# A change to a kernel

A Trainium2 kernel in Tile for eight cores. Each change is traced through the code before it is run; then its result is given, and at the end why.

## The inputs

From the reference program:

~~~python
D_MODEL = 1024
BATCH = 1
SEQ = 512
DEPTH = 1
GRID_W = 64
CTX_LEN = 256
N_MIXERS = 2
RMS_EPS = 1e-6
HG_HEADS = 8
HG_KDIM = D_MODEL // HG_HEADS
HG_VDIM = D_MODEL // HG_HEADS
HG_CHUNK = 64
N_HG = (DEPTH + N_MIXERS - 1) // N_MIXERS
S5_GROUP = 16
S5_GROUPS = D_MODEL // S5_GROUP
S5_STATE = 64
S5_EIG_MAX = -1e-4
S5_DT_MIN = 1e-3
S5_DT_MAX = 1e-1
N_S5 = DEPTH // N_MIXERS
N_EXPERTS = 32
TOP_K = 4
D_FF = D_MODEL
SWIGLU_ALPHA = 1.702
SWIGLU_LIMIT = 7.0
MOE_BLOCK = 128
kernel_name = "hybrid_hgrn2_s5_moe_prefix_dit"
F32 = jnp.float32
_drawn_inputs = setup_float32
def setup_float32(seed: int = 0) -> dict:
    key = jax.random.key(0)
    keys = iter(jax.random.split(key, 40))
    def normal(shape, scale):
        return jax.random.normal(next(keys), shape, F32) * scale
    def gain(shape):
        return 1.0 + normal(shape, 0.02)
    d, g, p, gc = D_MODEL, S5_GROUPS, S5_STATE, S5_GROUP
    n_idx = jnp.arange(p, dtype=F32)
    return {
        "x": normal((BATCH, SEQ, d), 1.0),
        "c": normal((BATCH, d), 1.0),
        "ctx": normal((BATCH, CTX_LEN, d), 1.0),
        "c_ctx": normal((d,), 1.0),
        "mod_w": normal((DEPTH, d, 6 * d), d ** -0.5),
        "mod_b": normal((DEPTH, 6 * d), 0.02),
        "norm1_g": gain((DEPTH, d)),
        "norm2_g": gain((DEPTH, d)),
        "hg_w_in": normal((N_HG, d, 5 * d), d ** -0.5),
        "hg_lb_logits": normal((N_HG + 1, 2, d), 0.1),
        "hg_norm_g": gain((N_HG, d)),
        "hg_w_out": normal((N_HG, d, d), d ** -0.5),
        "s5_a_re": -0.5 + normal((N_S5, 2, g, p), 0.01),
        "s5_a_im": math.pi * n_idx + normal((N_S5, 2, g, p), 0.01),
        "s5_log_dt": jax.random.uniform(next(keys), (N_S5, 2, g), F32, math.log(S5_DT_MIN), math.log(S5_DT_MAX)),
        "s5_b_re": normal((N_S5, g, p, gc), (2 * gc) ** -0.5),
        "s5_b_im": normal((N_S5, g, p, gc), (2 * gc) ** -0.5),
        "s5_c_re": normal((N_S5, 2, g, gc, p), p ** -0.5),
        "s5_c_im": normal((N_S5, 2, g, gc, p), p ** -0.5),
        "s5_d": normal((N_S5, d), 1.0),
        "s5_w_glu": normal((N_S5, d, 2 * d), d ** -0.5),
        "s5_b_glu": normal((N_S5, 2 * d), 0.02),
        "router_w": normal((DEPTH, d, N_EXPERTS), d ** -0.5),
        "router_b": normal((DEPTH, N_EXPERTS), 0.01),
        "moe_w1": normal((DEPTH, N_EXPERTS, d, 2 * D_FF), d ** -0.5),
        "moe_b1": normal((DEPTH, N_EXPERTS, 2 * D_FF), 0.02),
        "moe_w2": normal((DEPTH, N_EXPERTS, D_FF, d), D_FF ** -0.5),
        "moe_b2": normal((DEPTH, N_EXPERTS, d), 0.02),
        "final_g": gain((d,)),
    }
def setup_float32(seed=0):
    import zlib
    import numpy as np
    out = dict(_drawn_inputs(seed))
    spreads = {}
    factors = {'ctx': 3.467,
     'hg_lb_logits': 5.943,
     'router_b': 2.955,
     'moe_b1': 6.654,
     'moe_b2': 8.0,
     'final_g': 2.726}
    for name, (base, spread) in spreads.items():
        noise = np.random.default_rng([zlib.crc32(name.encode()), seed]).standard_normal(out[name].shape)
        drawn = base * np.exp(spread * noise) if base else spread * noise
        out[name] = jnp.asarray(drawn.astype(out[name].dtype))
    for name, factor in factors.items():
        out[name] = (out[name] * factor).astype(out[name].dtype)
    return out
def setup_inputs():
    return {k: jnp.asarray(v).astype(jnp.bfloat16) for k, v in setup_float32(0).items()}
~~~

## The kernel

This version passes the check below. Parts that the changes do not touch are left out, as marked.

~~~python
from concourse import mybir
import concourse.bass as bass
BF = mybir.dt.bfloat16
F32 = mybir.dt.float32
I32 = mybir.dt.int32
ALU = mybir.AluOpType
ACT = mybir.ActivationFunctionType
AX = mybir.AxisListType
ET = mybir.EngineType
G8 = [list(range(8))]
EPS = 1e-6
def input_shard_spec():
    ab = ("core_a", "core_b")
    abh = ("core_a", "core_b", "hbm")
    return {
        "mod_w": (None, None, abh),
        "mod_b": (None, abh),
        "moe_w1": (None, ab, None, None),
        "moe_b1": (None, ab, None),
        "moe_w2": (None, ab, "hbm", None),
    }
def kernel(tc, ins, outs):
    nc = tc.nc
    V, S, P, T = nc.vector, nc.scalar, nc.gpsimd, nc.tensor
    pid = nc.partition_id()
    half = pid % 2
    ftab = nc.dram_tensor("ftab", [512, 1024], BF, kind="Internal")
    ytab = nc.dram_tensor("ytab", [640, 1024], BF, kind="Internal")
    def coll(dst, src, **kw):
        with tc.collective(replica_groups=G8, shared_outs=[dst], sems=1) as cc:
            inc = cc.remote_dma_broadcast_einops(dst, src, remote_sem=cc.sems[0], **kw)
            cc.wait_inc(cc.sems[0], inc, acquire=[dst])
    def bc(ap, shape):
        return ap.to_broadcast(shape)
    with tc.sbuf_pool(name="const", bufs=1) as cp, \
# ... lines 36 to 38 left out
        def ps(dt=F32):
            return pp.tile([128, 512 if dt == F32 else 1024], dt, name="ps", tag="ps")
        W1, W2 = {}, {}
        def alloc_expert(e, pool):
            W1[e] = pool.tile([128, 8, 2, 512], BF, name=f"w1_{e}", tag="w1")
            W2[e] = pool.tile([128, 4, 1024], BF, name=f"w2_{e}", tag="w2")
        def load_pieces(e, i0=0, i1=12):
            src = ins["moe_w1"][0, e].rearrange("(k p) (g c) -> p k g c", p=128, g=2)
            src2 = ins["moe_w2"][0, e].rearrange("(k p) n -> p k n", p=128)
            for i in range(i0, i1):
                if i < 8:
                    k, g = (i % 4) * 2, i // 4
                    nc.sync.dma_start(out=W1[e][:, k:k + 2, g, :],
                                      in_=src[:, k:k + 2, g, bass.ds(half * 512, 512)])
                else:
                    nc.sync.dma_start(out=W2[e][:, i - 8, :], in_=src2[:, i - 8, :])
        def load_expert(e, pool):
            alloc_expert(e, pool)
            load_pieces(e)
        ones_m = cp.tile([128, 128], BF, name="ones_m")
        V.memset(ones_m[:], 1.0)
        ident = cp.tile([128, 128], BF, name="ident")
        P.affine_select(out=ident[:], in_=ones_m[:], pattern=[[-1, 128]], compare_op=ALU.is_equal,
                        fill=0.0, base=0, channel_multiplier=1)
        epsc = cp.tile([128, 1], F32, name="epsc")
        V.memset(epsc[:], EPS)
        vec = cp.tile([128, 51], F32, name="vec")
        n1g, n2g, fg, hng = vec[:, 16:24], vec[:, 24:32], vec[:, 32:40], vec[:, 40:41]
        mods = cp.tile([128, 8, 12], F32, name="mods")
        modv = mods[:].rearrange("p r (j a) -> p (r j) a", a=2)
        sh1, sc1, g1 = modv[:, 0:8], modv[:, 8:16], modv[:, 16:24, 0]
        sh2, sc2, g2 = modv[:, 24:32, 0], modv[:, 32:40, 0], modv[:, 40:48, 0]
        hT = cp.tile([128, 8, 64], F32, name="hT")
        s2 = cp.tile([128, 8], F32, name="s2")
        oa = cp.tile([128, 8, 64], BF, name="oa")
        with tc.sbuf_pool(name="front", bufs=1) as fp:
            NV = 51
            stg = fp.tile([NV, 128], BF, name="stg")
            r8 = lambda ap: ap.rearrange("(k p) -> k p", p=128)
            nc.scalar.dma_start(out=stg[0:8, :], in_=r8(ins["c"][0]))
            nc.scalar.dma_start(out=stg[8:16, :], in_=r8(ins["c_ctx"][:]))
            nc.scalar.dma_start(out=stg[45:51, :], in_=r8(ins["mod_b"][0]))
            nc.scalar.dma_start(out=stg[16:24, :], in_=r8(ins["norm1_g"][0]))
            nc.scalar.dma_start(out=stg[24:32, :], in_=r8(ins["norm2_g"][0]))
            nc.scalar.dma_start(out=stg[32:40, :], in_=r8(ins["final_g"][:]))
            nc.sync.dma_start(out=stg[40:41, :], in_=ins["hg_norm_g"][:, bass.ds(pid * 128, 128)])
            nc.sync.dma_start(out=stg[41:45, :],
                              in_=ins["hg_lb_logits"][:, :, bass.ds(pid * 128, 128)].rearrange("l d c -> (l d) c"))
            modw = fp.tile([128, 8, 768], BF, name="modw", tag="modw")
            mws = ins["mod_w"][0].rearrange("(k p) n -> p k n", p=128)
            for k in range(0, 8, 2):
                nc.sync.dma_start(out=modw[:, k:k + 2, :], in_=mws[:, k:k + 2, :])
            xr = fp.tile([128, 6, 1024], BF, name="xr", tag="xr")
            xs = ins["x"][0].rearrange("(t p) d -> p t d", p=128)
            cs = ins["ctx"][0].rearrange("(t p) d -> p t d", p=128)
            for t in range(4):
                nc.sync.dma_start(out=xr[:, t, :], in_=xs[:, t, :])
            for t in range(2):
                nc.sync.dma_start(out=xr[:, 4 + t, :], in_=cs[:, t, :])
            win = fp.tile([128, 8, 5, 128], BF, name="win")
            wis = ins["hg_w_in"][0].rearrange("(k p) (g c) -> p k g c", p=128, g=5)
            GO = (2, 3, 1, 0, 4)
            for i, g in enumerate(GO):
                nc.sync.dma_start(out=win[:, :, i, :], in_=wis[:, :, g, bass.ds(pid * 128, 128)])
            xo = fp.tile([64, 1024], BF, name="xo")
            nc.sync.dma_start(out=xo[:], in_=ins["x"][0, bass.ds(pid * 64, 64), :])
            wout = fp.tile([128, 8, 1024], BF, name="wout")
            wos = ins["hg_w_out"][0].rearrange("(h p) n -> p h n", p=128)
            for h in range(0, 8, 2):
                nc.sync.dma_start(out=wout[:, h:h + 2, :], in_=wos[:, h:h + 2, :])
            rwb = cp.tile([128, 8, 32], BF, name="rwb")
            nc.sync.dma_start(out=rwb[:], in_=ins["router_w"][0].rearrange("(k p) e -> p k e", p=128))
            rbb = cp.tile([64, 32], BF, name="rbb")
            nc.sync.dma_start(out=rbb[:], in_=ins["router_b"][0:1, :].to_broadcast([64, 32]))
            b2 = cp.tile([32, 1024], BF, name="b2")
            nc.sync.dma_start(out=b2[:], in_=ins["moe_b2"][0])
            b1t = cp.tile([128, 2, 512], BF, name="b1t")
            P.memset(b1t[:], 0.0)
            for g in range(2):
                nc.sync.dma_start(out=b1t[0:8, g, :],
                                  in_=ins["moe_b1"][0].rearrange("e (g x) -> e g x", g=2)[:, g, bass.ds(half * 512, 512)])
            zt = cp.tile([128, 1024], BF, name="zt")
            P.memset(zt[:], 0.0)
            nc.sync.dma_start(out=ytab[:].rearrange("(q t) c -> q t c", t=5),
                              in_=bc(zt[:].rearrange("p (o c) -> p o c", o=1), [128, 5, 1024]))
            for e in range(2):
                load_expert(e, wpa)
            alloc_expert(2, wpa)
            S.preload_act_table_set("natural_log_exp_and_others")
            vps = ps(BF)
            T.transpose(vps[:, 0:NV], stg[:], ident[0:NV, 0:NV])
            V.tensor_copy(vec[:], vps[:, 0:NV])
            def sigmoid(dst, zc, tmp):
                S.activation(tmp, zc, ACT.Exp, scale=-1.0)
                S.activation(tmp, tmp, ACT.Ln, bias=1.0)
                S.activation(dst, tmp, ACT.Exp, scale=-1.0)
            cc_ = fp.tile([128, 16], F32, name="cc_")
            V.tensor_scalar(out=cc_[:], in0=vec[:, 0:16], scalar1=-80.0, scalar2=None, op0=ALU.max)
            sg_c = fp.tile([128, 16], F32, name="sg_c")
            sigmoid(sg_c[:], cc_[:], cc_[:])
            lbm = fp.tile([128, 2], F32, name="lbm")
            V.tensor_tensor(out=lbm[:], in0=vec[:, 41:43], in1=vec[:, 43:45], op=ALU.max)
            lbe = fp.tile([128, 2, 2], F32, name="lbe")
            V.tensor_tensor(out=lbe[:], in0=vec[:, 41:45].rearrange("p (l d) -> p l d", d=2),
                            in1=bc(lbm[:].rearrange("p (o d) -> p o d", o=1), [128, 2, 2]), op=ALU.subtract)
            S.activation(lbe[:], lbe[:], ACT.Exp)
            sc_b = fp.tile([128, 4, 8], BF, name="sc_b")
# ... lines 146 to 149 left out
            lbs = fp.tile([128, 2], F32, name="lbs")
            V.tensor_tensor(out=lbs[:], in0=lbe[:, 0], in1=lbe[:, 1], op=ALU.add)
            V.reciprocal(lbs[:], lbs[:])
            omb = fp.tile([128, 2], F32, name="omb")
            V.tensor_tensor(out=omb[:], in0=lbe[:, 1], in1=lbs[:], op=ALU.mult)
            lb = fp.tile([128, 2], F32, name="lb")
            V.tensor_tensor(out=lb[:], in0=lbe[:, 0], in1=lbs[:], op=ALU.mult)
            nomb = fp.tile([128, 2], F32, name="nomb")
# ... lines 158 to 163 left out
            mod_mine = fp.tile([128, 6, 2], F32, name="mod_mine")
# ... lines 165 to 169 left out
            xT = fp.tile([128, 8, 768], BF, name="xT")
            ssq = fp.tile([128, 6], F32, name="ssq")
            rst = fp.tile([128, 6], F32, name="rst")
            for t in range(6):
                junk = fp.tile([128, 1024], BF, name="junk", tag="sqx")
# ... lines 175 to 186 left out
            s1 = fp.tile([128, 8, 2], F32, name="s1")
# ... lines 188 to 190 left out
            wl = fp.tile([128, 8, 5, 128], BF, name="wl", tag="modw")
            wc = fp.tile([128, 8, 3, 128], BF, name="wc")
            def scale_w(a, b_):
                for k in range(8):
                    V.tensor_scalar(out=wl[:, k, a:b_, :], in0=win[:, k, a:b_, :], scalar1=s1[:, k, 0:1], scalar2=None,
                                    op0=ALU.mult)
                c_ = min(b_, 3)
                for k in range(8):
                    S.activation(wc[:, k, a:c_, :], win[:, k, a:c_, :], ACT.Copy, scale=s1[:, k, 1:2])
            scale_w(0, 2)
            shb = fp.tile([128, 8, 2, 2], BF, name="shb")
            V.tensor_copy(shb[:, :, 0, :], sh1)
            V.tensor_tensor(out=shb[:, :, 1, :], in0=sh1, in1=shb[:, :, 0, :], op=ALU.subtract)
            bia = fp.tile([128, 5, 2], F32, name="bia")
            def bias_of(g0, g1_):
                bps = ps()
                for g in range(g0, g1_):
                    for k in range(8):
                        T.matmul(bps[:, (g - g0) * 4:(g - g0) * 4 + 4], lhsT=win[:, k, g, :],
                                 rhs=shb[:, k].rearrange("p a b -> p (a b)"), start=(k == 0), stop=(k == 7))
                bpv = bps[:, 0:(g1_ - g0) * 4].rearrange("p (g a b) -> p g a b", a=2, b=2)
                V.tensor_copy(bia[:, g0:g1_], bpv[:, :, 0])
                V.tensor_tensor(out=bia[:, g0:g1_], in0=bia[:, g0:g1_], in1=bpv[:, :, 1], op=ALU.add)
            def proj(g, lo, hi):
                p = ps()
                w = wl if lo < 512 else wc
                for k in range(8):
                    T.matmul(p[:, 0:hi - lo], lhsT=w[:, k, g, :], rhs=xT[:, k, lo:hi], start=(k == 0), stop=(k == 7))
                return p
            def clampz(dst, p, g, a, n):
                V.tensor_scalar(out=dst, in0=p[:, 0:n], scalar1=bia[:, g, a:a + 1], scalar2=-80.0, op0=ALU.add, op1=ALU.max)
            zc = [fp.tile([128, 768], F32, name=f"zc{d}") for d in range(2)]
            zq = fp.tile([128, 512], F32, name="zq", tag="zq")
            zg = fp.tile([128, 512], F32, name="zg")
            sgm = [fp.tile([128, 768], F32, name=f"sgm{d}") for d in range(2)]
            lf = zc
            kk = [fp.tile([128, 768], BF, name=f"kk{d}") for d in range(2)]
            qp = [fp.tile([128, 512], BF, name=f"qp{d}") for d in range(2)]
            kp = [fp.tile([128, 768], BF, name=f"kp{d}") for d in range(2)]
            kpT = [fp.tile([128, 6, 128], BF, name=f"kpT{d}") for d in range(2)]
            Aall = [fp.tile([128, 12], F32, name=f"A{d}") for d in range(2)]
            at = [fp.tile([128, 12], F32, name=f"at{d}") for d in range(2)]
            ee = [fp.tile([128, 768], BF, name=f"ee{d}") for d in range(2)]
            eq = [fp.tile([128, 512], BF, name=f"eq{d}") for d in range(2)]
            orders = [[8, 9, 10, 11] + list(range(8)), [11, 10, 9, 8] + list(range(7, -1, -1))]
            bdl = fp.tile([128, 4, 768], F32, name="bdl", tag="xr")
            ref, lst = (31, 32), (63, 0)
            smask = [fp.tile([128, 12, 64], BF, name=f"smask{d}") for d in range(2)]
# ... lines 239 to 242 left out
            cmask = fp.tile([128, 2, 4, 64], BF, name="cmask")
# ... lines 244 to 250 left out
            def gate_act(d):
                sigmoid(sgm[d][:], zc[d][:], zc[d][:])
                S.activation(lf[d][:], sgm[d][:], ACT.Ln, scale=omb[:, d:d + 1], bias=lb[:, d:d + 1])
                P.tensor_scalar(out=kk[d][:], in0=sgm[d][:], scalar1=nomb[:, d:d + 1], scalar2=omb[:, d:d + 1],
                                op0=ALU.mult, op1=ALU.add)
            def bview(d):
                return bdl[:, d * 2, :].rearrange("p (c t) -> p c t", t=64)
            def dview(d):
                return bdl[:, d * 2 + 1, :].rearrange("p (c t) -> p c t", t=64)
            def scan(d):
                bf_, sm = bdl[:, d * 2, :], smask[d][:].rearrange("p c t -> p (c t)")
                if d == 0:
                    V.tensor_tensor_scan(bf_, sm, lf[d][:], 0.0, ALU.mult, ALU.add)
                else:
                    V.tensor_tensor_scan(bf_[:, ::-1], sm[:, ::-1], lf[d][:, ::-1], 0.0, ALU.mult, ALU.add)
            def delta(d):
                V.tensor_tensor(out=dview(d), in0=bview(d), in1=bc(bview(d)[:, :, ref[d]:ref[d] + 1], [128, 12, 64]),
                                op=ALU.subtract)
                S.activation(ee[d][:], bdl[:, d * 2 + 1, :], ACT.Exp, scale=-1.0)
                S.activation(eq[d][:], bdl[:, d * 2 + 1, 0:512], ACT.Exp)
            def chunk_decay(d):
                def setA(dst, src, n):
                    V.tensor_tensor(out=at[d][:, dst:dst + n], in0=bview(d)[:, dst:dst + n, ref[d]],
                                    in1=dview(d)[:, src:src + n, lst[d]], op=ALU.add)
# ... lines 275 to 283 left out
            def kprime(d):
                V.tensor_tensor(out=kp[d][:], in0=kk[d][:], in1=ee[d][:], op=ALU.mult)
                tp = ps(BF)
                for t in range(6):
                    T.transpose(tp[:, t * 128:(t + 1) * 128], kp[d][:, t * 128:(t + 1) * 128], ident[:])
                S.activation(kpT[d][:].rearrange("p t c -> p (t c)"), tp[:, 0:768], ACT.Copy)
# ... lines 290 to 306 left out
            sq_ = fp.tile([128, 512], F32, name="sq_", tag="sqx")
            sigmoid(sq_[:], zq[:], sq_[:])
            vv = fp.tile([128, 6, 128], BF, name="vv")
# ... lines 310 to 317 left out
            vb = fp.tile([128, 2, 128], F32, name="vb")
            vbp = ps()
            identf = fp.tile([128, 128], F32, name="identf")
            P.tensor_copy(identf[:], ident[:])
            onesf = fp.tile([128, 128], F32, name="onesf")
            P.memset(onesf[:], 1.0)
            for a in range(2):
                dg = fp.tile([128, 128], F32, name="dg", tag="dg", bufs=2)
# ... lines 326 to 334 left out
            qs = fp.tile([128, 512], BF, name="qs")
# ... lines 336 to 345 left out
            def Uap(d, c):
                hh = c % 2
                if c >= 8:
                    i = d * 2 + (c - 8) // 2
                    return ucx[hh][:, i * 128:(i + 1) * 128]
                return ul[d][hh][:, (c // 2) * 128:(c // 2 + 1) * 128]
# ... lines 352 to 363 left out
            X = [[fp.tile([128, 128], F32, name=f"X{d}{i}") for i in range(2)] for d in range(2)]
            Tst = [fp.tile([128, 8, 128], BF, name=f"T{d}") for d in range(2)]
            scs = fp.tile([128, 2, 4, 64], BF, name="scs")
            for i in range(12):
                for d in range(2):
                    c = orders[d][i]
                    A = Aall[d][:, c:c + 1]
# ... lines 371 to 391 left out
            for i in range(8):
                for d in range(2):
                    c = i if d == 0 else 7 - i
                    hh = c % 2
                    T.matmul(op_[hh][:, (c // 2) * 64:(c // 2) * 64 + 64], lhsT=Tst[d][:, c, :],
                             rhs=qp[d][:, c * 64:(c + 1) * 64], start=False, stop=(i >= 4), skip_group_check=True)
            sgg = fp.tile([128, 512], F32, name="sgg", tag="sqx")
            sigmoid(sgg[:], zg[:], sgg[:])
            gs = zg
            P.tensor_tensor(out=gs[:], in0=zg[:], in1=sgg[:], op=ALU.mult)
            o_sb = fp.tile([128, 4, 2, 64], F32, name="o_sb", tag="zq")
            osq = fp.tile([128, 4, 2, 64], BF, name="osq", tag="osq")
            for hh in range(2):
                src = op_[hh][:, 0:256].rearrange("p (c t) -> p c t", t=64)
                S.activation(osq[:, :, hh, :], src, ACT.Square)
                V.scalar_tensor_tensor(out=o_sb[:, :, hh, :], in0=src, scalar=hng,
                                       in1=gs[:].rearrange("p (c h t) -> p c h t", h=2, t=64)[:, :, hh, :],
                                       op0=ALU.mult, op1=ALU.mult)
            msp = ps()
            T.matmul(msp[:], lhsT=ones_m[:], rhs=osq[:].rearrange("p c h t -> p (c h t)"), start=True, stop=True)
            lno = fp.tile([128, 512], F32, name="lno", tag="sqx")
            S.activation(lno[:], msp[:], ACT.Ln, scale=1.0 / 128, bias=epsc[:])
            S.activation(lno[:], lno[:], ACT.Exp, scale=-0.5)
            og = fp.tile([128, 512], BF, name="og", tag="osq")
            V.tensor_tensor(out=og[:], in0=o_sb[:].rearrange("p c h t -> p (c h t)"), in1=lno[:], op=ALU.mult)
            coll(oa[:], og[:], rearrange="R p (S s) -> S p R s")
            V.tensor_copy(W1[2][0:1, 0, 0, 0:1], oa[0:1, 0, 0:1])
            load_pieces(2, 0, 6)
            yp = ps()
            for m in range(8):
                for h in range(8):
                    T.matmul(yp[:, m * 64:(m + 1) * 64], lhsT=wout[:, h, m * 128:(m + 1) * 128], rhs=oa[:, h, :],
                             start=(h == 0), stop=(h == 7))
        k1b = lambda ap: bc(ap.rearrange("p (k o) -> p k o", o=1), [128, 8, 64])
        tk = lambda ap: bc(ap.rearrange("p (o s) -> p o s", o=1), [128, 8, 64])
        with tc.sbuf_pool(name="wB", bufs=3) as wpb, tc.sbuf_pool(name="mid", bufs=1) as mp, \
                tc.sbuf_pool(name="moe", bufs=1) as xp:
            tri = mp.tile([128, 128], BF, name="tri")
            P.affine_select(out=tri[:], in_=ones_m[:], pattern=[[1, 128]], compare_op=ALU.is_gt,
                            fill=0.0, base=0, channel_multiplier=-1)
            iod = mp.tile([128, 256], BF, name="iod")
            P.iota(iod[:], pattern=[[1, 256]], base=0, channel_multiplier=0, allow_small_or_imprecise_dtypes=True)
            sel = mp.tile([128, 8, 16], BF, name="sel")
            P.memset(sel[:], 1.0)
            for r in range(8):
                P.affine_select(out=sel[:, r, :], in_=sel[:, r, :], pattern=[[-1, 16]], compare_op=ALU.is_equal,
                                fill=0.0, base=-16 * r, channel_multiplier=1)
            sel16 = mp.tile([128, 16], BF, name="sel16")
            V.tensor_reduce(out=sel16[:], in_=sel[:].rearrange("p r u -> p u r"), axis=AX.X, op=ALU.max)
            sele = mp.tile([128, 8, 128], BF, name="sele")
            P.memset(sele[:], 1.0)
            P.affine_select(out=sele[:], in_=sele[:], pattern=[[-1, 8], [0, 128]], compare_op=ALU.is_equal,
                            fill=0.0, base=0, channel_multiplier=1)
            rc = mp.tile([128, 4, 8, 5], BF, name="rc")
            P.iota(rc[:, :, :, 0], pattern=[[0, 4], [0, 8]], base=0, channel_multiplier=4,
                   allow_small_or_imprecise_dtypes=True)
            P.iota(rc[:, :, :, 1], pattern=[[1, 4], [0, 8]], base=0, channel_multiplier=0,
                   allow_small_or_imprecise_dtypes=True)
            P.memset(rc[:, :, :, 2], 1.0)
            basep = mp.tile([128, 1], F32, name="basep")
            P.iota(basep[:], pattern=[[0, 1]], base=512, channel_multiplier=1, allow_small_or_imprecise_dtypes=True)
            negm = mp.tile([128, 1], F32, name="negm")
            P.iota(negm[:], pattern=[[0, 1]], base=-512, channel_multiplier=-1, allow_small_or_imprecise_dtypes=True)
            rwf = mp.tile([128, 8, 32], F32, name="rwf")
            P.tensor_copy(rwf[:], rwb[:])
            V.scalar_tensor_tensor(out=s2[:], in0=sc2, scalar=1.0, in1=n2g, op0=ALU.add, op1=ALU.mult)
            yt = mp.tile([128, 8, 64], F32, name="yt")
            V.tensor_tensor(out=yt[:], in0=yp[:].rearrange("p (k s) -> p k s", s=64), in1=k1b(g1), op=ALU.mult)
            V.tensor_tensor(out=hT[:], in0=hT[:], in1=yt[:], op=ALU.add)
            def rms_T(src, nm):
                sq = mp.tile([128, 8, 64], BF, name=nm + "sq", tag="rmsq")
                S.activation(sq[:], src, ACT.Square)
                p = ps()
                for k in range(8):
                    T.matmul(p[:, 0:64], lhsT=ones_m[:], rhs=sq[:, k, :], start=(k == 0), stop=(k == 7))
                r = mp.tile([128, 64], F32, name=nm + "r")
                S.activation(r[:], p[:, 0:64], ACT.Ln, scale=1.0 / 1024, bias=epsc[:])
                S.activation(r[:], r[:], ACT.Exp, scale=-0.5)
                return r
            r2 = rms_T(hT[:], "r2")
            fT = mp.tile([128, 8, 64], F32, name="fT")
            V.tensor_tensor(out=fT[:], in0=hT[:], in1=k1b(s2[:]), op=ALU.mult)
            V.tensor_tensor(out=fT[:], in0=fT[:], in1=tk(r2[:]), op=ALU.mult)
            V.tensor_tensor(out=fT[:], in0=fT[:], in1=k1b(sh2), op=ALU.add)
            fTb = mp.tile([128, 8, 64], BF, name="fTb")
            S.activation(fTb[:], fT[:], ACT.Copy)
# ... lines 478 to 481 left out
            for k in range(8):
                T.transpose(ftp[0:64, k * 128:(k + 1) * 128], fTb[:, k, :], ident[:])
            ftok = mp.tile([64, 1024], BF, name="ftok")
            V.tensor_copy(ftok[:], ftp[0:64, :])
            coll(ftab[:].rearrange("(r s) c -> r s c", r=8), ftok[:], repeat="R s c -> S R s c")
            lg = mp.tile([64, 32], F32, name="lg")
            V.tensor_tensor(out=lg[:], in0=lp[0:64, 0:32], in1=rbb[:], op=ALU.add)
            mx = mp.tile([64, 8], F32, name="mx")
            V.max(mx[:], lg[:])
            nmx = mp.tile([64, 1], F32, name="nmx")
            V.tensor_scalar(out=nmx[:], in0=mx[:, 0:1], scalar1=-1.0, scalar2=None, op0=ALU.mult)
            ex = mp.tile([64, 32], F32, name="ex")
            S.activation(ex[:], lg[:], ACT.Exp, bias=nmx[:])
            S.preload_act_table_set("sigmoid_and_others")
            exm = mp.tile([64, 32], F32, name="exm")
            V.scalar_tensor_tensor(out=exm[:], in0=lg[:], scalar=mx[:, 3:4], in1=ex[:], op0=ALU.is_ge, op1=ALU.mult)
            es = mp.tile([64, 1], F32, name="es")
            V.tensor_reduce(out=es[:], in_=exm[:], axis=AX.X, op=ALU.add)
            V.reciprocal(es[:], es[:])
            wd = mp.tile([64, 4, 2, 8], F32, name="wd")
            V.tensor_scalar(out=wd[:], in0=bc(exm[:].rearrange("p (g o e) -> p g o e", o=1, e=8), [64, 4, 2, 8]),
                            scalar1=es[:], scalar2=None, op0=ALU.mult)
            wo = mp.tile([128, 4, 8], F32, name="wo")
            coll(wo[:], wd[:].rearrange("p g d e -> p (g d e)"), rearrange="R (u t) (S e) -> S (R u) t e",
                 sizes=dict(t=4))
            M = mp.tile([128, 4, 8], F32, name="M")
            V.tensor_scalar(out=M[:], in0=wo[:], scalar1=0.0, scalar2=None, op0=ALU.is_gt)
            pre = mp.tile([128, 5, 8], F32, name="pre")
            V.memset(pre[:, 0], 0.0)
            for t in range(4):
                V.tensor_tensor(out=pre[:, t + 1], in0=pre[:, t], in1=M[:, t], op=ALU.add)
            totb = mp.tile([128, 8], BF, name="totb")
            V.tensor_copy(totb[:], pre[:, 4])
            cps = ps()
            T.matmul(cps[:, 0:8], lhsT=tri[:], rhs=totb[:], start=True, stop=True)
            T.matmul(cps[:, 8:16], lhsT=ones_m[:], rhs=totb[:], start=True, stop=True)
            pos = mp.tile([128, 4, 8], F32, name="pos")
            V.tensor_tensor(out=pos[:], in0=pre[:, 0:4], in1=bc(cps[:, 0:8].rearrange("p (o e) -> p o e", o=1), [128, 4, 8]),
                            op=ALU.add)
            V.scalar_tensor_tensor(out=pos[:], in0=pos[:], scalar=1.0, in1=M[:], op0=ALU.add, op1=ALU.mult)
            V.tensor_scalar(out=pos[:], in0=pos[:], scalar1=-1.0, scalar2=None, op0=ALU.add)
            V.tensor_copy(rc[:, :, :, 3], wo[:])
            V.tensor_tensor(out=rc[:, :, :, 4], in0=wo[:], in1=rc[:, :, :, 3], op=ALU.subtract)
            cnt = mp.tile([1, 8], I32, name="cnt")
            V.tensor_copy(cnt[:], cps[0:1, 8:16])
            gix, six, wsx = {}, {}, {}
            FIX = [None]
            def xt_(shape, dt, name, tag, bufs):
                d = FIX[0]
                if d is None:
                    return xp.tile(shape, dt, name=name, tag=tag, bufs=bufs)
                if name not in d:
                    d[name] = xp.tile(shape, dt, name=name, tag=tag + "x", bufs=1)
                return d[name]
            def ps_(nm, dt=F32):
                d = FIX[0]
                if d is None:
                    return ps(dt)
                if nm not in d:
                    d[nm] = ps(dt)
                return d[nm]
            def mkidx(es_, c0, nc_, tag):
                n = len(es_)
                w = 128 * nc_
                ip = ps_("hp0")
                if c0:
                    pc = xt_([128, 4, n], F32, "pc", "pc", 1)
                    V.tensor_scalar(out=pc[:], in0=pos[:, :, es_[0]:es_[0] + n], scalar1=-128.0 * c0, scalar2=None,
                                    op0=ALU.add)
                else:
                    pc = pos[:, :, es_[0]:es_[0] + n]
                for i, e in enumerate(es_):
                    Pd = xt_([128, 4, w], BF, "Pd%d" % nc_, "Pd%d" % nc_, 2)
                    for t in range(4):
                        V.tensor_scalar(out=Pd[:, t, :], in0=iod[:, 0:w],
                                        scalar1=pc[:, t, i:i + 1], scalar2=None, op0=ALU.is_equal)
                    for c in range(nc_):
                        o = (c * n + i) * 5
                        for t in range(4):
                            T.matmul(ip[:, o:o + 5], lhsT=Pd[:, t, c * 128:c * 128 + 128], rhs=rc[:, t, e, :],
                                     start=(t == 0), stop=(t == 3))
                m = n * nc_
                iv = xt_([128, m, 5], F32, "iv", "iv" + tag, 1)
                V.tensor_copy(iv[:].rearrange("p n f -> p (n f)"), ip[:, 0:m * 5])
                t2 = xt_([128, m], F32, "t2", "t2" + tag, 1)
                V.tensor_tensor(out=t2[:], in0=iv[:, :, 0], in1=iv[:, :, 1], op=ALU.add)
                gi = xt_([128, m], I32, "gi", "gi" + tag, 1)
                V.tensor_copy(gi[:], t2[:])
                V.scalar_tensor_tensor(out=t2[:], in0=iv[:, :, 2], scalar=negm[:], in1=t2[:], op0=ALU.mult, op1=ALU.add)
                si = xt_([128, m], I32, "si", "si" + tag, 1)
                V.tensor_scalar(out=si[:], in0=t2[:], scalar1=basep[:], scalar2=None, op0=ALU.add)
                ws = xt_([128, m], F32, "ws", "ws" + tag, 1)
                V.tensor_tensor(out=ws[:], in0=iv[:, :, 3], in1=iv[:, :, 4], op=ALU.add)
                for c in range(nc_):
                    for i, e in enumerate(es_):
                        j = c * n + i
                        gix[e, c0 + c], six[e, c0 + c], wsx[e, c0 + c] = gi[:, j:j + 1], si[:, j:j + 1], ws[:, j:j + 1]
                return gi
            XG, XE, AC, AT = {}, {}, {}, {}
            gl = xp.tile([128, 512], F32, name="gl")
            sg = xp.tile([128, 512], F32, name="sg")
            li = xp.tile([128, 512], F32, name="li")
            xg_ = [xp.tile([128, 1024], BF, name=f"xg{i}") for i in range(3)]
            xe_ = [xp.tile([128, 8, 128], BF, name=f"xe{i}") for i in range(3)]
            ac_ = [xp.tile([128, 512], BF, name=f"ac{i}") for i in range(3)]
            aT_ = [xp.tile([128, 4, 128], BF, name=f"aT{i}") for i in range(3)]
            ye_ = [xp.tile([128, 1024], BF, name=f"ye{i}") for i in range(2)]
            def stG(e, c):
                xg = XG[e, c] = xg_[e % 2 if c == 0 else 2]
                P.indirect_dma_start(xg[:], None, ftab[:], bass.IndirectOffsetOnAxis(ap=gix[e, c], axis=0))
            def stT(e, c):
                xg = XG[e, c]
                tp = ps_("tp", BF)
                for k in range(8):
                    T.transpose(tp[:, k * 128:(k + 1) * 128], xg[:, k * 128:(k + 1) * 128], ident[:])
                xe = XE[e, c] = xe_[e % 2 if c == 0 else 2]
                V.tensor_copy(xe[:].rearrange("p k s -> p (k s)"), tp[:])
            def up(e, c, g):
                hp = ps_("hp%d" % g)
                T.matmul(hp[:], lhsT=sele[:, e, :], rhs=b1t[:, g, :], start=True, stop=False)
                for k in range(8):
                    T.matmul(hp[:], lhsT=XE[e, c][:, k, :], rhs=W1[e][:, k, g, :], start=False, stop=(k == 7))
                return hp
            def stA(e, c):
                hp = up(e, c, 0)
                V.tensor_scalar(out=gl[:], in0=hp[:], scalar1=7.0, scalar2=None, op0=ALU.min)
                S.activation(sg[:], gl[:], ACT.Sigmoid, scale=1.702)
                V.tensor_tensor(out=gl[:], in0=gl[:], in1=sg[:], op=ALU.mult)
                hp = up(e, c, 1)
                V.tensor_scalar(out=li[:], in0=hp[:], scalar1=7.0, scalar2=-7.0, op0=ALU.min, op1=ALU.max)
                ac = AC[e, c] = ac_[e % 2 if c == 0 else 2]
                V.scalar_tensor_tensor(out=ac[:], in0=li[:], scalar=1.0, in1=gl[:], op0=ALU.add, op1=ALU.mult)
            def stB0(e, c):
                ac = AC[e, c]
                ap_ = ps_("tp", BF)
                for j in range(4):
                    T.transpose(ap_[:, j * 128:(j + 1) * 128], ac[:, j * 128:(j + 1) * 128], ident[:])
                aT = AT[e, c] = aT_[e % 2 if c == 0 else 2]
                V.tensor_copy(aT[:].rearrange("p j s -> p (j s)"), ap_[:, 0:512])
            def stB1(e, c):
                aT = AT[e, c]
                ye = ye_[(e + c) % 2]
                for h in range(2):
                    y2 = ps_("hp%d" % h)
                    for j in range(4):
                        T.matmul(y2[:], lhsT=aT[:, j, :], rhs=W2[e][:, j, h * 512:(h + 1) * 512],
                                 start=(j == 0), stop=(j == 3))
                    S.activation(ye[:, h * 512:(h + 1) * 512], y2[:], ACT.Copy, scale=wsx[e, c])
                P.indirect_dma_start(ytab[:], bass.IndirectOffsetOnAxis(ap=six[e, c], axis=0), ye[:], None,
                                     compute_op=ALU.add)
            mkidx([0], 0, 2, "s")
            stG(0, 0)
            gi1 = mkidx([1], 0, 2, "t")
            stG(1, 0)
            stG(0, 1)
            stT(0, 0)
            P.tensor_copy(W1[2][0:1, 4, 1, 0:1], gi1[0:1, 0:1])
            load_pieces(2, 6)
            for e in range(3, 6):
                load_expert(e, wpb)
            wb = mp.tile([64, 32], BF, name="wb")
            V.tensor_copy(wb[:].rearrange("p (g e) -> p g e", e=8), wd[:, :, 0, :])
            wtp = ps(BF)
            T.transpose(wtp[0:32, 0:64], wb[:], ident[0:64, 0:64])
            wT = mp.tile([32, 64], BF, name="wT")
            V.tensor_copy(wT[:], wtp[0:32, 0:64])
            N = {}
            def guard(e, c):
                if e not in N:
                    N[e] = nc.values_load(cnt[0:1, e:e + 1], min_val=0, max_val=512)
                return tc.If(N[e] > 128 * c)
            XF = {}
            def more(e, c):
                with guard(e, c):
                    mkidx([e], c, 1, "x")
                    stG(e, c)
                    stT(e, c)
                    stA(e, c)
                    stB0(e, c)
                    stB1(e, c)
                    if c < 3:
                        more(e, c + 1)
            def extraA(e):
                FIX[0] = XF
                with guard(e, 1):
                    stT(e, 1)
                    stA(e, 1)
                FIX[0] = None
            def extraB(e):
                FIX[0] = XF
                with guard(e, 1):
                    stB0(e, 1)
                    stB1(e, 1)
                    more(e, 2)
                FIX[0] = None
            for i in range(9):
                if i >= 1:
                    stB0(i - 1, 0)
                if i < 8:
                    stA(i, 0)
                if i == 0:
                    mkidx([2, 3, 4], 0, 2, "u")
                if i == 1:
                    mkidx([5, 6, 7], 0, 2, "v")
                if i + 2 < 8:
                    stG(i + 2, 0)
                if i + 1 < 8:
                    stT(i + 1, 0)
                if i >= 1:
                    stB1(i - 1, 0)
                if i >= 1:
                    extraB(i - 1)
                if i < 8:
                    extraA(i)
                    if i + 1 < 8:
                        stG(i + 1, 1)
                if i >= 1:
                    if i - 1 + 6 < 8:
                        load_expert(i - 1 + 6, wpa)
            S.preload_act_table_set("natural_log_exp_and_others")
            yr = wpa.tile([128, 4, 1024], BF, name="yr", tag="w2")
            coll(yr[:], ytab[0:512, :], rearrange="R (S u t) c -> S (R u) t c",
                 sizes=dict(t=4, u=16))
            fin = ps()
            fv = fin[:].rearrange("p (k t u) -> p k t u", k=8, t=4)
            wTv = wT[:].rearrange("e (u t) -> e t u", t=4)
            for k in range(8):
                for t in range(4):
                    T.matmul(fv[:, k, t, :], lhsT=yr[:, t, k * 128:(k + 1) * 128], rhs=sel16[:], start=True, stop=False)
                    T.matmul(fv[:, k, t, :], lhsT=b2[:, k * 128:(k + 1) * 128], rhs=wTv[:, t, :], start=False, stop=True)
            for k in range(8):
                V.scalar_tensor_tensor(out=hT[:, k, :].rearrange("p (u t) -> p u t", t=4),
                                       in0=fv[:, k].rearrange("p t u -> p u t"), scalar=g2[:, k:k + 1],
                                       in1=hT[:, k, :].rearrange("p (u t) -> p u t", t=4), op0=ALU.mult, op1=ALU.add)
            r3 = rms_T(hT[:], "r3")
            yt2 = mp.tile([128, 8, 64], F32, name="yt2", tag="yt")
            V.tensor_tensor(out=yt2[:], in0=hT[:], in1=k1b(fg), op=ALU.mult)
            ob = mp.tile([128, 8, 64], BF, name="ob", tag="fTb")
            V.tensor_tensor(out=ob[:], in0=yt2[:], in1=tk(r3[:]), op=ALU.mult)
            otp = ps(BF)
            for k in range(8):
                T.transpose(otp[0:64, k * 128:(k + 1) * 128], ob[:, k, :], ident[:])
            ot = mp.tile([64, 1024], BF, name="ot", tag="ftok")
            V.tensor_copy(ot[:], otp[0:64, :])
            oall = wpa.tile([128, 4, 1024], BF, name="oall", tag="w2")
            coll(oall[:], ot[:], repeat="R (u t) c -> S (R u) t c", sizes=dict(t=4))
            nc.sync.dma_start(out=outs[0][0].rearrange("(p t) d -> p t d", t=4), in_=oall[:])
~~~

## The check

Each version is built for the chip and then run in the instruction-level simulator with its race detector on. The run must end, and the outputs must be finite and agree with the reference within bounds. A version can fail by a data race, a semaphore race, a deadlock, NaN or inf, wrong values, a read of memory that it has not written, or a refusal by the build. The simulator fills memory that was never written with NaN and refuses most reads of bytes that still belong to an earlier tile. Tile gives a tile its slot at its first write; tiles of one tag take their slots in the order in which the code first writes them, while other ready work may be reordered; a deadlock over slots is found when the kernel is built. The race detector takes semaphore waits and drains, with what follows from them, as order. Queue order serves between TensorE's matmuls and transposes, except in the row-tile case below; on another engine it does not order a compute instruction's write after an earlier compute instruction's read, whatever the distance. It also counts as data races, when nothing orders them, two engines on one PSUM bank and 32-partition quadrant, reads included; two matmuls from different row tiles of one tiling mode into one bank and quadrant; and two Pool instructions in which different Q7 cores both read or both write the same 16 partitions, the cores being counted from each operand's start partition. A wait on an engine's compute instruction covers its earlier compute instructions. Most reads of SBUF or PSUM bytes last written under another tensor's name are refused, padding included.

## Change 1, to the kernel above

~~~diff
--- before.py
+++ after.py
@@ -450,6 +450,10 @@
             P.memset(rc[:, :, :, 2], 1.0)
             basep = mp.tile([128, 1], F32, name="basep")
             P.iota(basep[:], pattern=[[0, 1]], base=512, channel_multiplier=1, allow_small_or_imprecise_dtypes=True)
+            fgr = mp.tile([128, 512], BF, name="fgr")
+            for i in range(2):
+                nc.sync.dma_start(out=fgr[i * 64:i * 64 + 64, :],
+                                  in_=bc(ins["final_g"][i * 512:i * 512 + 512].rearrange("(o d) -> o d", o=1), [64, 512]))
             negm = mp.tile([128, 1], F32, name="negm")
             P.iota(negm[:], pattern=[[0, 1]], base=-512, channel_multiplier=-1, allow_small_or_imprecise_dtypes=True)
             rwf = mp.tile([128, 8, 32], F32, name="rwf")
@@ -501,9 +505,39 @@
             wd = mp.tile([64, 4, 2, 8], F32, name="wd")
             V.tensor_scalar(out=wd[:], in0=bc(exm[:].rearrange("p (g o e) -> p g o e", o=1, e=8), [64, 4, 2, 8]),
                             scalar1=es[:], scalar2=None, op0=ALU.mult)
+            wb = mp.tile([64, 32], BF, name="wb")
+            V.tensor_copy(wb[:].rearrange("p (g e) -> p g e", e=8), wd[:, :, 0, :])
+            wtp = ps(BF)
+            T.transpose(wtp[0:32, 0:64], wb[:], ident[0:64, 0:64])
+            wT = mp.tile([32, 64], BF, name="wT")
+            V.tensor_copy(wT[:], wtp[0:32, 0:64])
             wo = mp.tile([128, 4, 8], F32, name="wo")
             coll(wo[:], wd[:].rearrange("p g d e -> p (g d e)"), rearrange="R (u t) (S e) -> S (R u) t e",
                  sizes=dict(t=4))
+            identf2 = mp.tile([128, 128], F32, name="identf2")
+            P.tensor_copy(identf2[:], ident[:])
+            onef = mp.tile([128, 64], F32, name="onef")
+            P.memset(onef[:], 1.0)
+            pairm = mp.tile([128, 2, 64], F32, name="pairm")
+            for i in range(2):
+                P.tensor_tensor(out=pairm[:, i, :], in0=identf2[:, 0:64], in1=identf2[:, 64:128], op=ALU.add)
+            selt = mp.tile([128, 4, 64], BF, name="selt")
+            P.memset(selt[:], 0.0)
+            for t in range(4):
+                P.tensor_copy(selt[:, t, :].rearrange("p (u t) -> p t u", t=4)[:, t, :], sel16[:])
+            hps = ps()
+            gps = ps()
+            for k in range(8):
+                sl = slice((k // 4) * 64, (k // 4) * 64 + 64)
+                cl = slice((k % 4) * 128, (k % 4) * 128 + 128)
+                dgk = mp.tile([128, 128], F32, name="dgk", tag="dgk", bufs=2)
+                P.tensor_scalar(out=dgk[:], in0=identf2[:], scalar1=g2[:, k:k + 1], scalar2=None, op0=ALU.mult)
+                T.matmul(hps[sl, cl], lhsT=hT[:, k, :], rhs=identf2[:], start=True, stop=True)
+                T.matmul(gps[sl, cl], lhsT=onef[:], rhs=dgk[:], start=True, stop=True)
+            htok = mp.tile([128, 512], F32, name="htok")
+            S.activation(htok[:], hps[:], ACT.Copy)
+            g2r = mp.tile([128, 512], F32, name="g2r")
+            S.activation(g2r[:], gps[:], ACT.Copy)
             M = mp.tile([128, 4, 8], F32, name="M")
             V.tensor_scalar(out=M[:], in0=wo[:], scalar1=0.0, scalar2=None, op0=ALU.is_gt)
             pre = mp.tile([128, 5, 8], F32, name="pre")
@@ -553,8 +587,8 @@
                 for i, e in enumerate(es_):
                     Pd = xt_([128, 4, w], BF, "Pd%d" % nc_, "Pd%d" % nc_, 2)
                     for t in range(4):
-                        V.tensor_scalar(out=Pd[:, t, :], in0=iod[:, 0:w],
-                                        scalar1=pc[:, t, i:i + 1], scalar2=None, op0=ALU.is_equal)
+                        (V if t < 3 else P).tensor_scalar(out=Pd[:, t, :], in0=iod[:, 0:w],
+                                                          scalar1=pc[:, t, i:i + 1], scalar2=None, op0=ALU.is_equal)
                     for c in range(nc_):
                         o = (c * n + i) * 5
                         for t in range(4):
@@ -631,7 +665,7 @@
                                      compute_op=ALU.add)
             mkidx([0], 0, 2, "s")
             stG(0, 0)
-            gi1 = mkidx([1], 0, 2, "t")
+            gi1 = mkidx([1, 2], 0, 2, "t")
             stG(1, 0)
             stG(0, 1)
             stT(0, 0)
@@ -639,16 +673,8 @@
             load_pieces(2, 6)
             for e in range(3, 6):
                 load_expert(e, wpb)
-            wb = mp.tile([64, 32], BF, name="wb")
-            V.tensor_copy(wb[:].rearrange("p (g e) -> p g e", e=8), wd[:, :, 0, :])
-            wtp = ps(BF)
-            T.transpose(wtp[0:32, 0:64], wb[:], ident[0:64, 0:64])
-            wT = mp.tile([32, 64], BF, name="wT")
-            V.tensor_copy(wT[:], wtp[0:32, 0:64])
             N = {}
             def guard(e, c):
-                if e not in N:
-                    N[e] = nc.values_load(cnt[0:1, e:e + 1], min_val=0, max_val=512)
                 return tc.If(N[e] > 128 * c)
             XF = {}
             def more(e, c):
@@ -675,20 +701,20 @@
                     more(e, 2)
                 FIX[0] = None
             for i in range(9):
+                if i < 8:
+                    N[i] = nc.values_load(cnt[0:1, i:i + 1], min_val=0, max_val=512)
                 if i >= 1:
                     stB0(i - 1, 0)
                 if i < 8:
                     stA(i, 0)
-                if i == 0:
-                    mkidx([2, 3, 4], 0, 2, "u")
-                if i == 1:
-                    mkidx([5, 6, 7], 0, 2, "v")
                 if i + 2 < 8:
                     stG(i + 2, 0)
                 if i + 1 < 8:
                     stT(i + 1, 0)
                 if i >= 1:
                     stB1(i - 1, 0)
+                if i < 3:
+                    mkidx([[3, 4], [5, 6], [7]][i], 0, 2, "uvw"[i])
                 if i >= 1:
                     extraB(i - 1)
                 if i < 8:
@@ -703,26 +729,33 @@
             coll(yr[:], ytab[0:512, :], rearrange="R (S u t) c -> S (R u) t c",
                  sizes=dict(t=4, u=16))
             fin = ps()
-            fv = fin[:].rearrange("p (k t u) -> p k t u", k=8, t=4)
-            wTv = wT[:].rearrange("e (u t) -> e t u", t=4)
-            for k in range(8):
-                for t in range(4):
-                    T.matmul(fv[:, k, t, :], lhsT=yr[:, t, k * 128:(k + 1) * 128], rhs=sel16[:], start=True, stop=False)
-                    T.matmul(fv[:, k, t, :], lhsT=b2[:, k * 128:(k + 1) * 128], rhs=wTv[:, t, :], start=False, stop=True)
-            for k in range(8):
-                V.scalar_tensor_tensor(out=hT[:, k, :].rearrange("p (u t) -> p u t", t=4),
-                                       in0=fv[:, k].rearrange("p t u -> p u t"), scalar=g2[:, k:k + 1],
-                                       in1=hT[:, k, :].rearrange("p (u t) -> p u t", t=4), op0=ALU.mult, op1=ALU.add)
-            r3 = rms_T(hT[:], "r3")
-            yt2 = mp.tile([128, 8, 64], F32, name="yt2", tag="yt")
-            V.tensor_tensor(out=yt2[:], in0=hT[:], in1=k1b(fg), op=ALU.mult)
-            ob = mp.tile([128, 8, 64], BF, name="ob", tag="fTb")
-            V.tensor_tensor(out=ob[:], in0=yt2[:], in1=tk(r3[:]), op=ALU.mult)
-            otp = ps(BF)
-            for k in range(8):
-                T.transpose(otp[0:64, k * 128:(k + 1) * 128], ob[:, k, :], ident[:])
-            ot = mp.tile([64, 1024], BF, name="ot", tag="ftok")
-            V.tensor_copy(ot[:], otp[0:64, :])
+            for i in range(2):
+                sl, cl = slice(i * 64, i * 64 + 64), slice(i * 512, i * 512 + 512)
+                T.matmul(fin[sl, :], lhsT=wT[:], rhs=b2[:, cl], start=True, stop=False)
+            for t in range(4):
+                for i in range(2):
+                    sl, cl = slice(i * 64, i * 64 + 64), slice(i * 512, i * 512 + 512)
+                    T.matmul(fin[sl, :], lhsT=selt[:, t, :], rhs=yr[:, t, cl], start=False, stop=(t == 3))
+            hf = mp.tile([128, 512], F32, name="hf")
+            V.tensor_tensor(out=hf[:], in0=fin[:], in1=g2r[:], op=ALU.mult)
+            V.tensor_tensor(out=hf[:], in0=hf[:], in1=htok[:], op=ALU.add)
+            hsq = mp.tile([128, 512], BF, name="hsq")
+            hss = mp.tile([128, 1], F32, name="hss")
+            S.activation(hsq[:], hf[:], ACT.Square, accum_out=hss[:])
+            ssp = ps()
+            T.matmul(ssp[:, 0:1], lhsT=pairm[:].rearrange("p a b -> p (a b)"), rhs=hss[:], start=True, stop=True)
+            r3 = mp.tile([128, 1], F32, name="r3")
+            S.activation(r3[:], ssp[:, 0:1], ACT.Ln, scale=1.0 / 1024, bias=epsc[:])
+            S.activation(r3[:], r3[:], ACT.Exp, scale=-0.5)
+            ob = [mp.tile([128, 256], BF, name=f"ob{i}") for i in range(2)]
+            for i in range(2):
+                V.scalar_tensor_tensor(out=ob[i][:], in0=hf[:, i * 256:i * 256 + 256], scalar=r3[:],
+                                       in1=fgr[:, i * 256:i * 256 + 256], op0=ALU.mult, op1=ALU.mult)
             oall = wpa.tile([128, 4, 1024], BF, name="oall", tag="w2")
-            coll(oall[:], ot[:], repeat="R (u t) c -> S (R u) t c", sizes=dict(t=4))
-            nc.sync.dma_start(out=outs[0][0].rearrange("(p t) d -> p t d", t=4), in_=oall[:])
+            oav = oall[:].rearrange("p a (b j) -> p (a b) j", j=256).rearrange("p (i r) j -> p i r j", i=2)
+            for i in range(2):
+                coll(oav[:, i], ob[i][:], repeat="R p f -> S p R f")
+                for h, eng in enumerate((nc.sync, nc.scalar)):
+                    c0 = h * 512 + i * 256
+                    eng.dma_start(out=outs[0][0][:, c0:c0 + 256].rearrange("(r s) j -> s r j", s=64),
+                                  in_=oav[h * 64:h * 64 + 64, i])
~~~

### Trace

1. Hunks in order.
 - (a) `fgr` [128,512] BF in `mp`, two broadcast DMAs from `final_g`.
 - (b) `wb`, `wtp`, `wT` move up before `coll(wo)`. New in `mp`: `identf2`, `onef`, `pairm`, `selt`, `dgk` (2 slots), `htok`, `g2r`. New PSUM tiles: `hps`, `gps`, of tag "ps".
 - (c) `Pd[:, 3]` is made on Pool.
 - (d) `mkidx([1, 2])` replaces `mkidx([1])`.
 - (e) `values_load` moves to the top of trip i.
 - (f) the later index groups become [3,4], [5,6], [7], with tags u, v, w, placed after `stB1`.
 - (g) the tail is token-major: `fin`, `hf`, `hsq`, `hss`, `ssp`, `r3`, two `ob` tiles, two collectives into halves of `oall`, and four output DMAs.

2. `fgr`: rows 0-63 get `final_g[0:512]` and rows 64-127 get `final_g[512:1024]`. Both halves are written before the tail reads them. Closed.

3. `hps` and `gps`: `hps[sl, cl]` for k=0 is partitions 0-63, columns 0-127; k=3 is columns 384-511; k=4 is partitions 64-127, columns 0-127; k=7 is columns 384-511. `lhsT=hT[:, k, :]` is [128,64] and rhs is the fp32 identity, so row s holds token s, features k*128 onward. Each is a whole group with `start=True, stop=True`. Does a later start damage earlier columns? The Trainium skill's PSUM page says that `first_mm` clears bits and not data, and no group there is reopened. `onef.T @ dgk` gives g2 broadcast over 64 rows. The output starts 0 and 64 are legal column positions.

4. `pairm[p, i, m]` is 1 where p%64 == m, so the product with `hss` adds the two halves for both rows of a token. `selt[p, t, u*4+t] = sel16[p, u]`, and `yr` keeps R*16+u in its partition, so the sum over R lands on token u*4+t. The layout is right. All Pool operands start at partition 0, so each Q7 core stays on its own partitions. None is in PSUM.

5. `Pd`: V writes t=0..2 and Pool writes t=3 of the same tile, in disjoint bytes; the matmuls read all four. `iod`, `pos` and `pc` are in SBUF. With 2 slots, the third tile waits for the first tile's matmuls, which need only earlier V and Pool writes. No cycle.

6. Index timing. Trip 0: `stG(2,0)` needs `gix[2,0]`, written by `mkidx([1, 2])`; `stG(1,1)` likewise. Trip 1: `stG(3,0)` needs group u from trip 0. Trip 2: `stG(4,0)`, also u. Trip 3: `stG(5,0)`, group v. Trip 5: `stG(7,0)`, group w from trip 2. `FIX[0]` is None at these calls. `gi1[0:1,0:1]` still exists. The copy into `W1[2][0:1,4,1,0:1]` is overwritten by piece 6 (k=4, g=1). Closed.

7. `N`: trip 0 loads N[0] before `extraA(0)`; trip i uses N[i-1] and N[i]; trip 8 uses N[7] from trip 7. `more` reads N[e] for e = i-1. No KeyError.

8. `fin`: i=0 covers quadrants 0-1 and i=1 covers quadrants 2-3. `start=True` on the `wT` matmul of each, then four accumulating matmuls. The zero region is bank × quadrants written, so the second start does not clear the first's bits. The K=32 and K=128 operands both start at row 0. `fin[sl, :]` is 512 fp32, one bank. Sound.

9. Tail: `hf` takes one PSUM input at a time. `hss` is [128,1] F32 from `accum_out`, then `Ln` and `Exp` give 1/sqrt. `ob[i]` at partition h*64+s holds feature h*512+i*256+j. The output DMA has `c0 = h * 512 + i * 256` and rows (r s). These agree. `oav[:, 0]` and `oav[:, 1]` are separate 4096-byte runs per partition, so the collectives do not overlap. Each has its own `sems=1`.

10. Space. The new tiles have tags of their own, while the removed tiles `yt2`, `ob`, `ot` shared the tags "yt", "fTb", "ftok", which remain. So nothing is given back for them. Does it still fit? Bytes per partition, padded to 32:
 - Weights: w1 is 8*2*512*2 = 16384, w2 is 4*1024*2 = 8192, together 24576. `wpb` has `bufs=3`. `wpa`'s line is left out, but experts 0, 1 and 2 all sit in it before expert 0 is used, since `W1[2]` is written in the front phase; that needs three. 6*24576 = 147456.
 - `const`: 256+256+32+224+384+2048+32+1024+512+64+2048+2048+2048 = 10976.

11. `mid` before: `tri` 256, `iod` 512, `sel` 256, `sel16` 32, `sele` 2048, `rc` 320, `basep` and `negm` 64, `rwf` 1024, `yt` 2048, "rmsq" 1024, r2 and r3 512, `fT` 2048, `fTb` 1024, `ftok` 2048, the `lg` to `es` group 480, `wd` 256, `wo` and `M` 256, `pre`/`totb`/`pos`/`cnt` 352, `wb` and `wT` 192: 14752.
 New: `fgr` 1024, `identf2` 512, `onef` 256, `pairm` 512, `selt` 512, `dgk` 1024, `htok` 2048, `g2r` 2048, `hf` 2048, `hsq` 1024, `hss` 32, `ob` 1024: 12064. The r3 tile shrinks from 256 to 32. After: 26592.

12. `moe`: `gl`/`sg`/`li` 6144, xg 6144, xe 6144, ac 3072, aT 3072, ye 4096: 28672. Pd2 4096, Pd1x 1024, pc 32. iv over six tags 64+96+96+96+64+32 = 448, and t2/gi/si/ws 6*4*32 = 768. Total 35040 (before: 34880).

13. Totals. Before: 147456+10976+14752+34880 = 208064. After: 147456+10976+26592+35040 = 220064. The Trainium skill's SBUF page gives 224 KiB active less 16 KiB of descriptor scratch, about 208 KiB or 212992 bytes. The passing kernel has 4928 bytes left; the new one is over by 7072. Left-out lines can only add tiles.

14. Could something escape this sum? `front` is closed before `wB`, `mid` and `moe` open, so it is not counted. Those three are open together, with `const` and `wpa` still live: both are read in the tail. Without `offset=`, slots are shared only within a tag, so `htok`, `hf` and the rest each keep their own bytes. As a cross-check on the limit, the printed `front` tiles come to about 124.7 KB; with `wpa` and `const` that phase is about 209 KB, also just below 212992.

15. Weighing: indices, guards, layouts, accumulation bits and the collectives trace clean. The one fault is space: about 12 KB added where under 5 KB was free, met at the build on every schedule. The remaining doubt is whether the builder's real limit is above 212992. Forecast: the build refuses for lack of SBUF space.

Verdict before the run: the build refuses it (chance of passing: 17 in 100).

### Result

The version was refused by the build.

~~~text
ValueError: Not enough space for pool "moe" with 34.21875 kb per partition, max_allocated=0 in MemoryType.SB. There was 27.15625 kb per partition left
Pool allocated at kernel.py:479
~~~

## Trying a fix

Steps 11 to 14 found it. Step 12's `moe` total, 35040 bytes, is the message's 34.21875 kb; 27.15625 kb was left, so 7232 bytes are missing, 160 more than step 13 says. The new `mid` tiles use them up. A repair must reuse finished `mid` slots instead of adding slots.

~~~diff
--- before.py
+++ after.py
@@ -535,7 +535,7 @@
                 T.matmul(hps[sl, cl], lhsT=hT[:, k, :], rhs=identf2[:], start=True, stop=True)
                 T.matmul(gps[sl, cl], lhsT=onef[:], rhs=dgk[:], start=True, stop=True)
-            htok = mp.tile([128, 512], F32, name="htok")
+            htok = mp.tile([128, 512], F32, name="htok", tag="yt")
             S.activation(htok[:], hps[:], ACT.Copy)
-            g2r = mp.tile([128, 512], F32, name="g2r")
+            g2r = mp.tile([128, 512], F32, name="g2r", tag="fT")
             S.activation(g2r[:], gps[:], ACT.Copy)
             M = mp.tile([128, 4, 8], F32, name="M")
@@ -737,8 +737,8 @@
                     sl, cl = slice(i * 64, i * 64 + 64), slice(i * 512, i * 512 + 512)
                     T.matmul(fin[sl, :], lhsT=selt[:, t, :], rhs=yr[:, t, cl], start=False, stop=(t == 3))
-            hf = mp.tile([128, 512], F32, name="hf")
+            hf = mp.tile([128, 512], F32, name="hf", tag="ftok")
             V.tensor_tensor(out=hf[:], in0=fin[:], in1=g2r[:], op=ALU.mult)
             V.tensor_tensor(out=hf[:], in0=hf[:], in1=htok[:], op=ALU.add)
-            hsq = mp.tile([128, 512], BF, name="hsq")
+            hsq = mp.tile([128, 512], BF, name="hsq", tag="rmsq")
             hss = mp.tile([128, 1], F32, name="hss")
             S.activation(hsq[:], hf[:], ACT.Square, accum_out=hss[:])
@@ -748,5 +748,5 @@
             S.activation(r3[:], ssp[:, 0:1], ACT.Ln, scale=1.0 / 1024, bias=epsc[:])
             S.activation(r3[:], r3[:], ACT.Exp, scale=-0.5)
-            ob = [mp.tile([128, 256], BF, name=f"ob{i}") for i in range(2)]
+            ob = [mp.tile([128, 256], BF, name=f"ob{i}", tag="dgk", bufs=2) for i in range(2)]
             for i in range(2):
                 V.scalar_tensor_tensor(out=ob[i][:], in0=hf[:, i * 256:i * 256 + 256], scalar=r3[:],
~~~

`htok`, `g2r` and `hf` give back 2048 bytes each, `hsq` 1024 and the two `ob` tiles 1024: 8192 against 7232 missing, leaving 960. Each new tenant is written after the printed uses of the old one and fills its slot. The last reads of `fT` likely lie in the left-out router lines before `ftok`. The larger risk is a fault in the new tail or in its two collectives. Chance of passing: 66 in 100.

The patched version passed the check.

The run confirms that the space now suffices and that the new tail passes the check, though not on a chip. The patch cures the fault and keeps all of the change. It gives up some freedom: each new tile waits for the last use of its slot's earlier tile, as `g2r` does for `fT`. That the last reads of `fT` lie in left-out router lines was a guess. The sentence that a repair must reuse finished `mid` slots is too strict: the build asks only that the pools open together fit, so smaller or fewer tiles would also serve. No hunk was tested alone.

## Why change 1 failed

The deciding rule is that pools open together must fit in one partition, each tag holding its slots while its pool is open. The message shows it; the roughly 208 KiB usable comes from the Trainium skill's SBUF page. Before the change, the tail's `yt2`, `ob` and `ot` used the slots of "yt", "fTb" and "ftok", so it cost `mid` little.

On a chip. The build refuses this version, so no program exists and nothing reaches a chip.

The trace in hindsight. The forecast was right, and for the right cause. Steps 10 to 13 decided it, and step 12's total is exactly what the message asks for.

Step 13, "over by 7072", is false: the shortage was 7232. The step's count of the bytes left was therefore 160 too large against a limit of 212992. "4928 bytes left" would then be 4768.

Step 14, "about 124.7 KB", recounts to 125632 bytes of printed `front` tiles, or 210336 with `wpa` and `const`.

Step 10 inferred three `wpa` slots from a left-out line. The message fits that inference, and it settles the doubt about a much larger builder limit. The patched version's pass bears out what steps 3, 8 and 9 found sound: the bank halves, the accumulation and the tail's layout.

To carry over. When a change adds tiles to a pool that is open beside others, add up in bytes every pool live at that point. Check whether new tiles reuse tags of finished tiles, and whether tiles in a long-lived pool are still needed there.
